# A change to a kernel

A Trainium2 kernel in Tile. Each change is traced through the code before it is run; then its result is given, and at the end why.

## The inputs

From the reference program:

~~~python
D_MODEL = 2048
BATCH = 1
SEQ = 256
DEPTH = 1
D_MIX = D_MODEL
HEAD_DIM = 64
NSA_HEADS = 16
NSA_KV_GROUPS = 2
NSA_REP = NSA_HEADS // NSA_KV_GROUPS
NSA_WIDTH = NSA_HEADS * HEAD_DIM
KV_WIDTH = NSA_KV_GROUPS * HEAD_DIM
CMP_BLOCK = 32
CMP_STRIDE = 16
CMP_HIDDEN = 256
SEL_BLOCK = 64
SEL_TOPK = 16
WINDOW = 512
Q_BLOCK = 128
FORCED_SCORE = 1.0e4
SSM_WIDTH = D_MIX - NSA_WIDTH
SSM_HEADDIM = 64
SSM_HEADS = SSM_WIDTH // SSM_HEADDIM
SSM_GROUPS = 4
SSM_REP = SSM_HEADS // SSM_GROUPS
SSM_STATE = 128
CONV_WIDTH = 4
CHUNK = 256
XBC_WIDTH = SSM_WIDTH + 2 * SSM_GROUPS * SSM_STATE
ROPE_THETA = 500000.0
ROT_DIM = HEAD_DIM // 4
N_EXPERT_GROUPS = 4
EXPERTS_PER_GROUP = 8
N_EXPERTS = N_EXPERT_GROUPS * EXPERTS_PER_GROUP
EXPERT_TOPK = 2
D_EXPERT = 512
MOE_BLOCK = 128
DEEPNORM_ALPHA = (2 * DEPTH) ** 0.25
DEEPNORM_BETA = (8 * DEPTH) ** -0.25
NORM_EPS = 1e-5
PROJ_WIDTHS = (NSA_WIDTH, 6 * KV_WIDTH, 3 * NSA_HEADS, SSM_WIDTH, XBC_WIDTH, SSM_HEADS)
~~~

The reference program's inputs, by name, type and shape:

~~~text
x: float32 [1, 256, 2048]
positions: int32 [1, 256]
w_in: float32 [1, 2048, 4928]
cmp_k_pe: float32 [1, 32, 64]
cmp_k_w1: float32 [1, 2048, 256]
cmp_k_b1: float32 [1, 256]
cmp_k_w2: float32 [1, 256, 64]
cmp_v_pe: float32 [1, 32, 64]
cmp_v_w1: float32 [1, 2048, 256]
cmp_v_b1: float32 [1, 256]
cmp_v_w2: float32 [1, 256, 64]
conv_w: float32 [1, 4, 1, 2048]
conv_b: float32 [1, 2048]
dt_bias: float32 [1, 16]
a_log: float32 [1, 16]
d_skip: float32 [1, 16]
ssm_norm_w: float32 [1, 1024]
w_out: float32 [1, 2048, 2048]
ln1_g: float32 [1, 2048]
ln1_b: float32 [1, 2048]
w_router_group: float32 [1, 2048, 4]
b_router_group: float32 [1, 4]
w_router_expert: float32 [1, 2048, 32]
b_router_expert: float32 [1, 32]
w_gate: float32 [1, 32, 2048, 512]
w_up: float32 [1, 32, 2048, 512]
w_down: float32 [1, 32, 512, 2048]
ln2_g: float32 [1, 2048]
ln2_b: float32 [1, 2048]
~~~

## The kernel

This version passes the check below. Parts that the changes do not touch are left out, as marked.

~~~python
import math
from contextlib import ExitStack
import numpy as np
import concourse.bass as bass
import concourse.tile as tile
from concourse import mybir
from concourse._compat import with_exitstack
F32 = mybir.dt.float32
F32R = mybir.dt.float32r
BF16 = mybir.dt.bfloat16
I32 = mybir.dt.int32
AF = mybir.ActivationFunctionType
OP = mybir.AluOpType
X = mybir.AxisListType.X
PSUM = bass.MemoryType.PSUM
P = 128
T = 256
D = 2048
KT = D // P
NEG = -1.0e30
ALPHA = 2.0 ** 0.25
# ... lines 22 to 25 left out
TWO_PI_2 = float(np.float32(2 * math.pi - 6.28125))
TWO_PI_3 = float(np.float32(2 * math.pi - 6.28125 - float(np.float32(2 * math.pi - 6.28125))))
MAGIC = 12582912.0
NE = 32
CAP = 64
FE = 512
# ... lines 32 to 35 left out
QS = (14, 15)
KS = 16
YN_HI, YN_LO = 17, 18
XBC = (19, 20)
XTOK = (19, 20)
EARLY, CMP = 16, 19
CW1 = ((14, 15), (17, 18))
KHL, QHL = 20, (17, 20)
DXS, U2, ZS = 14, 15, 16
# ... lines 45 to 52 stand in the diff
def block_kernel(ctx: ExitStack, tc: tile.TileContext, I: dict, out: bass.AP):
    nc = tc.nc
    pe, dve, act, pool = nc.tensor, nc.vector, nc.scalar, nc.gpsimd
    consts = ctx.enter_context(tc.tile_pool(name="consts", bufs=1))
    big = ctx.enter_context(tc.tile_pool(name="big", bufs=1))
    ps = ctx.enter_context(tc.tile_pool(name="ps", bufs=1, space=PSUM))
    ctx.enter_context(tc.manual_schedule())
# ... lines 60 to 66 stand in the diff
    w_in, w_out = I["w_in"][0], I["w_out"][0]
    x_tok = [slot(XTOK[a], f"xtok{a}") for a in range(2)]
    def load_x(c):
        for a in range(2):
            nc.sync.dma_start(x_tok[a][:, c * 512:(c + 1) * 512], I["x"][0][a * P:(a + 1) * P, c * 512:(c + 1) * 512])
    early = slot(EARLY, "early")
    w_gd = early[:, :KT * 64].rearrange("p (k c) -> p k c", c=64)
    ident = consts.tile([P, P], F32, name="ident")
    dve.memset(ident, 1.0)
    pool.affine_select(ident, ident, pattern=[[1, P]], compare_op=OP.is_equal, fill=0.0, base=0,
                       channel_multiplier=-1)
    fctx = ExitStack()
# ... lines 79 to 84 stand in the diff
    nc.scalar.dma_start(pos_i, I["positions"][0].rearrange("(a p) -> p a", p=P))
    posc_i = fr.tile([16, 1], I32, name="posc_i")
    dve.memset(posc_i, 0)
    pa = I["positions"]
    nc.scalar.dma_start(posc_i[0:15, :], bass.AP(tensor=pa.tensor, offset=pa.offset + 31, ap=[[16, 15], [1, 1]]))
    dtb = fr.tile([P, 16], F32, name="dtb")
    nega = fr.tile([P, 16], F32, name="nega")
    dsk = fr.tile([P, 16], F32, name="dsk")
    cw2v = fr.tile([P, 2, 64], F32, name="cw2v")
    off, at = {}, 0
    for n, r in rows:
        off[n] = at
        at += r
    def load_gd(c):
        r = slice(512 * c, 512 * (c + 1))
        nc.sync.dma_start(w_gd[:, 4 * c:4 * c + 4, 0:48], w_in[r, 1792:1840].rearrange("(k p) c -> p k c", p=P))
        nc.sync.dma_start(w_gd[:, 4 * c:4 * c + 4, 48:64], w_in[r, 4912:4928].rearrange("(k p) c -> p k c", p=P))
    def load_small():
# ... lines 103 to 108 stand in the diff
        nc.gpsimd.dma_start(cw2v, I["cmp_v_w2"][0].rearrange("(k p) c -> p k c", p=P))
        nc.gpsimd.dma_start(ln1[:, 0], I["ln1_g"][0].rearrange("(p k) -> p k", p=P))
        nc.gpsimd.dma_start(ln1[:, 1], I["ln1_b"][0].rearrange("(p k) -> p k", p=P))
    identb = consts.tile([P, P], BF16, name="identb")
    identr = consts.tile([P, P], F32R, name="identr")
    maskb = consts.tile([P, P], BF16, name="maskb")
    dve.memset(maskb, 0.0)
    pool.affine_select(maskb, maskb, pattern=[[-1, P]], compare_op=OP.is_ge, fill=NEG, base=0,
                       channel_multiplier=1)
    sel = consts.tile([P, 2, 64], F32, name="sel")
    dve.memset(sel, 1.0)
    for j in range(2):
        pool.affine_select(sel[:, j], sel[:, j], pattern=[[-2, 64]], compare_op=OP.is_equal, fill=0.0, base=-j,
                           channel_multiplier=1)
    tri = consts.tile([P, T], F32, name="tri")
    dve.memset(tri, 1.0)
    pool.affine_select(tri, tri, pattern=[[1, T]], compare_op=OP.is_ge, fill=0.0, base=0,
                       channel_multiplier=-1)
    cm01 = consts.tile([P, 2, 16], F32, name="cm01")
    dve.memset(cm01, 1.0)
    pool.affine_select(cm01, cm01, pattern=[[P, 2], [-16, 16]], compare_op=OP.is_ge, fill=0.0, base=-31,
                       channel_multiplier=1)
    blockm = consts.tile([P, 8], F32, name="blockm")
    dve.memset(blockm, 1.0)
    pool.affine_select(blockm, blockm, pattern=[[-16, 8]], compare_op=OP.is_ge, fill=0.0, base=0,
                       channel_multiplier=1)
    pool.affine_select(blockm, blockm, pattern=[[16, 8]], compare_op=OP.is_ge, fill=0.0, base=15,
                       channel_multiplier=-1)
    oh2 = early[:64, 1408:1440].rearrange("p (j c) -> p j c", j=2)
    dve.memset(oh2, 1.0)
    for j in range(2):
        pool.affine_select(oh2[:, j], oh2[:, j], pattern=[[-1, 16]], compare_op=OP.is_equal, fill=0.0, base=-32 * j,
                           channel_multiplier=1)
    psel2 = early[:, 1280:1408].rearrange("p (j v c) -> p j v c", j=2, v=2)
    dve.memset(psel2, 1.0)
    for j in range(2):
        pool.affine_select(psel2[:, j], psel2[:, j], pattern=[[-64, 2], [-1, 32]], compare_op=OP.is_equal, fill=0.0,
                           base=-32 * j, channel_multiplier=1)
    psel = consts.tile([P, 2, 32], F32, name="psel")
    dve.tensor_add(psel, psel2[:, 0], psel2[:, 1])
    ones = consts.tile([P, P], F32, name="ones")
    dve.memset(ones, 1.0)
    onesb = consts.tile([P, P], BF16, name="onesb")
    dve.memset(onesb, 1.0)
    strictb = consts.tile([P, P], BF16, name="strictb")
    dve.memset(strictb, 1.0)
    pool.affine_select(strictb, strictb, pattern=[[1, P]], compare_op=OP.is_gt, fill=0.0, base=0,
                       channel_multiplier=-1)
# ... lines 157 to 163 stand in the diff
    pool.iota(bi, pattern=[[1, 8]], base=0, channel_multiplier=0, allow_small_or_imprecise_dtypes=True)
    ln1 = consts.tile([P, 2, KT], F32, name="ln1")
    dve.tensor_copy(identb, ident)
    dve.tensor_copy(identr, ident)
    cmneg = consts.tile([P, 2, 16], F32, name="cmneg")
    dve.tensor_scalar(cmneg, cm01, -1.0, -NEG, op0=OP.add, op1=OP.mult)
    ohr = consts.tile([64, 16], F32R, name="ohr")
    dve.tensor_add(ohr, oh2[:, 0], oh2[:, 1])
    chunks = [("a", 1024, 320), ("kv", 1280, 512), ("q0", 0, 512), ("q1", 512, 512)]
# ... lines 173 to 177 left out
    def load(i):
# ... lines 179 to 181 left out
        src = w_out if n[0] == "o" else w_in
# ... lines 183 to 205 left out
    xh = [slot(XT_HI[h], f"xh{h}", F32R).rearrange("p (k t) -> p k t", t=T) for h in range(2)]
    xl = [slot(XT_LO[h], f"xl{h}", F32R).rearrange("p (k t) -> p k t", t=T) for h in range(2)]
    def x_t(c):
        for a in range(2):
            pt = bank("t", "p_xt")
            for k in range(4):
                pe.transpose(pt[:, k * P:(k + 1) * P], x_tok[a][:, (4 * c + k) * P:(4 * c + k + 1) * P], ident)
            ptv = pt.rearrange("p (k t) -> p k t", k=4)
            k0 = 4 * (c % 2)
            hi = xh[c // 2][:, k0:k0 + 4, a * P:(a + 1) * P]
            act.copy(hi, ptv)
            dve.tensor_tensor(xl[c // 2][:, k0:k0 + 4, a * P:(a + 1) * P], ptv, f(hi), op=OP.subtract)
    cw1 = []
    def load_cw1():
        for kv, sl in enumerate(CW1):
            src = I["cmp_k_w1" if kv == 0 else "cmp_v_w1"][0].rearrange("(k p) c -> p k c", p=P)
            tl = [slot(s, "cw1").rearrange("p (k c) -> p k c", c=256) for s in sl]
# ... lines 223 to 235 stand in the diff
        ang = fr.tile([n, cols, 2, 8], F32, name=name + "_ang")
        for j in range(8):
            dve.tensor_scalar(ang[:, :, :, j], pf.to_broadcast([n, cols, 2]), float(INV_FREQ[j]), None, op0=OP.mult)
        k = fr.tile([n, cols, 2, 8], F32, name=name + "_k")
        dve.tensor_scalar(k[:, :, 0], ang[:, :, 0], 1.0 / (2 * math.pi), 0.25, op0=OP.mult, op1=OP.add)
        dve.tensor_scalar(k[:, :, 1], ang[:, :, 1], 1.0 / (2 * math.pi), None, op0=OP.mult)
        dve.tensor_scalar(k, k, MAGIC, None, op0=OP.add)
        dve.tensor_scalar(k, k, -MAGIC, None, op0=OP.add)
        kf = k.rearrange("p a b c -> p (a b c)")
        af = ang.rearrange("p a b c -> p (a b c)")
        for c in (TWO_PI_1, TWO_PI_2, TWO_PI_3):
            dve.scalar_tensor_tensor(af, kf, -c, af, op0=OP.mult, op1=OP.add)
        dve.tensor_scalar(ang[:, :, 0], ang[:, :, 0], math.pi / 2, None, op0=OP.add)
        dve.tensor_scalar(ang, ang, 3.1415925, -3.1415925, op0=OP.min, op1=OP.max)
        act.activation(tab, ang, AF.Sin)
    def rope(dst, src, cos, sin, tmp):
        x1, x2 = src[..., 0:8], src[..., 8:16]
        dve.tensor_mul(tmp[..., 0:8], x2, sin)
        dve.tensor_mul(tmp[..., 8:16], x1, sin)
# ... lines 255 to 262 left out
    def mm(i):
# ... lines 264 to 271 left out
        if n[0] in "xz":
            for j in range(4):
                dst = pb[j // 2][:, (j % 2) * T:(j % 2 + 1) * T]
                s = slice(j * P, (j + 1) * P)
                for k in range(4):
                    kt = 4 * k4 + k
                    pe.matmul(dst, hi[:, k, s], xk(xh, kt), start=(first and k == 0 and j % 2 == 0), stop=False,
                              skip_group_check=True)
                    pe.matmul(dst, hi[:, k, s], xk(xl, kt), start=False, stop=False, skip_group_check=True)
                    pe.matmul(dst, lo[:, k, s], xk(xh, kt), start=False, stop=(last and k == 3),
                              skip_group_check=True)
        else:
            for a in range(2):
                s = slice(a * P, (a + 1) * P)
                dst = pb[a][:, :w]
# ... lines 287 to 305 left out
    acc = {}
    stats = {}
    def evac(n):
# ... lines 309 to 318 left out
        elif n == "kv":
            for a in range(2):
# ... lines 321 to 327 left out
                tmp = wk.tile([P, 2, 2, 16], F32, name="krt", tag="qrt")
# ... lines 329 to 336 left out
        elif n[0] == "q":
            for a in range(2):
# ... lines 339 to 343 left out
                tmp = wk.tile([P, 8, 16], F32, name="qrt")
                src = wk.tile([P, 8, 16], F32, name="qrs")
# ... lines 346 to 351 left out
        elif n[0] == "x":
# ... lines 353 to 357 left out
            for b in range(2):
                cts = [4 * q4 + 2 * b + j for j in range(2)]
                src = [pb[b][:, j * T:(j + 1) * T] for j in range(2)]
                dst = [xbc[q4 // 2][:, ct % 8] for ct in cts]
# ... lines 362 to 387 left out
        act.activation(gf, gf, AF.Exp, scale=-1.0)
# ... lines 389 to 394 left out
        act.activation(dneg, dneg, AF.Ln, bias=1.0)
# ... lines 396 to 411 left out
        zero = wk.tile([64, T], F32, name="zero", tag="w1")
# ... lines 413 to 450 left out
        pt = bank("t", "p_hidt")
# ... lines 452 to 537 left out
    def cmp_probs_t(g):
        pt = bank("t", "p_pct")
# ... lines 540 to 543 left out
    PR, PT = {}, {}
    def scores(h):
        g, hh = h // 8, h % 8
        pr = wk.tile([P, 2, 2, T], F32, name="pr")
        nm = wk.tile([P, 2, 2], F32, name="nm")
# ... lines 549 to 567 left out
    def probs_t(h):
        pr = PR.pop(h)
        PT[h] = wk.tile([P, 2, 384], F32, name="pT")
        for y in range(2):
            pt = bank("t", "p_pt")[:, :384]
# ... lines 573 to 576 left out
    def heads_out(hp):
# ... lines 578 to 589 left out
        pe.matmul(po, vcb[g][:, 2 * hq:2 * hq + 2].rearrange("p h d -> p (h d)"), pcT[g], start=False, stop=True,
                  skip_group_check=True)
# ... lines 592 to 598 left out
    def xs_t(j, a):
# ... lines 600 to 602 left out
        pt = bank("t", "p_xs")
# ... lines 604 to 630 left out
    def heads_y(i):
        dc, dxs, u2 = ssm.pop(("dc", i)), ssm["dxs"], ssm["u2"]
        py = bank("o", "p_y")[:, :T]
        for u in range(2):
            pe.matmul(py[64 * u:64 * u + 64, :], dxs[:, 0, 2 * i + u], dc[:, u, :T], start=True, stop=False,
                      skip_group_check=True)
        for u in range(2):
            pe.matmul(py[64 * u:64 * u + 64, P:], dxs[:, 1, 2 * i + u], dc[:, u, T:], start=False, stop=True,
                      skip_group_check=True)
# ... lines 640 to 650 left out
    def group_norm(g):
        u2 = ssm["u2"]
        if g == 0:
            yh["1"] = slot(YS_HI, "ys_hi", F32R).rearrange("p (c t) -> p c t", t=T)
            yl["1"] = slot(YS_LO, "ys_lo", F32R).rearrange("p (c t) -> p c t", t=T)
        sq = wk.tile([P, 2, T], F32, name="sq", tag="w2")
        act.activation(sq, u2[:, 2 * g:2 * g + 2], AF.Square)
        pv = bank("t", "p_var")[:, :T]
        for n in range(2):
            pe.matmul(pv, ones, sq[:, n], start=(n == 0), stop=(n == 1))
        rs = wk.tile([P, T], F32, name="rs", tag="w1")
        act.activation(rs, pv, AF.Sqrt, scale=1.0 / 256.0, bias=epsc)
        dve.reciprocal(rs, rs)
        nw0 = off["ssm_norm_w"]
        for i in (2 * g, 2 * g + 1):
            dve.scalar_tensor_tensor(u2[:, i], u2[:, i], pcol[:, nw0 + i:nw0 + i + 1], rs, op0=OP.mult, op1=OP.mult)
            act.copy(yh["1"][:, i], u2[:, i])
            dve.tensor_tensor(yl["1"][:, i], u2[:, i], f(yh["1"][:, i]), op=OP.subtract)
    def reload_x():
        for a in range(2):
# ... lines 671 to 676 stand in the diff
    at_piece(0, x_t, 1)
    at_piece(1, x_t, 2)
    at_piece(2, x_t, 3)
    at_piece(2, load_cw1)
    at_piece(2, rope_table, cs, pos_i, P, 2, "cs")
    at_piece(3, rope_table, csc, posc_i, 16, 1, "csc")
    at_piece(3, params)
    at_piece(4, cmp_blocks, 0)
    at_piece(5, cmp_blocks, 1)
    at_piece(5, gates_dt)
    at_piece(8, cmp_hidden)
    at_piece(9, cmp_gelu)
    at_piece(9, keys_t, 0)
    at_piece(9, cmp_values_rep, 0)
    at_piece(10, cmp_keys)
    at_piece(10, cmp_values, 0)
    at_piece(11, keys_t, 1)
    at_piece(11, cmp_keys_t)
    at_piece(11, decay_sums)
# ... lines 696 to 700 left out
    at_piece(19, queries_t, 1, 1)
    at_piece(20, cmp_scores, 1)
    at_piece(24, cmp_values_rep, 1)
    for h in range(16):
        at_piece(16 + h, probs_t, h)
        if h % 2:
            at_piece(17 + h, heads_out, h // 2)
    at_piece(25, cmp_values, 1)
    at_piece(25, cmp_probs_t, 1)
    for h in range(16):
        at_piece(14 + h, scores, h)
    at_piece(32, xbc_silu)
    for j in range(2):
        for a in range(2):
            at_piece(33 + j, xs_t, j, a)
    for i in range(8):
        at_piece(34 + i, decays, i)
        at_piece(36 + i, heads_y, i)
    at_piece(39, reload_x)
# ... lines 720 to 725 stand in the diff
    load_small()
    for i in range(NP):
        split(i + 2)
# ... lines 729 to 870 stand in the diff
            for u in range(2):
# ... lines 872 to 894 stand in the diff
            for u in range(2):
                s = slice(64 * u, 64 * u + 64)
                dve.tensor_scalar(S[:, a, s], S[:, a, s], wt[:, a, 2 * pr + u:2 * pr + u + 1], None, op0=OP.mult)
        pt = bank("o", "p_sw")[:, :T]
        for a in range(2):
            pe.transpose(pt[:, a * P:(a + 1) * P], S[:, a], ident)
# ... lines 901 to 933 stand in the diff
                tl = [ring["tiles"].pop((nm, 2 * pr + u, q)) for u in range(2)]
                for k in range(4):
                    kk = 4 * q + k
# ... lines 937 to 951 stand in the diff
        aT = mw.tile([P, 4, P], F32, name="aT")
        act.copy(aT, pt.rearrange("p (q s) -> p q s", q=4))
        late = None
        for c in range(4):
            tl = [ring["tiles"].pop(("d", 2 * pr + u, c)) for u in range(2)]
            py = bank("acc", "p_dn")
            for q in range(4):
# ... lines 959 to 1003 stand in the diff
        e = nc.values_load(tabi[0:1, bass.ds(b, 1)], engines=[mybir.EngineType.SP], min_val=0, max_val=NE - 1)
        indb = ov.tile([P, NE], F32, name="indb")
        dve.tensor_copy(indb, ind[:, bass.ds(b, 1), :].rearrange("p o e -> p (o e)"))
        baseb = ov.tile([P, 1], F32, name="baseb")
        dve.tensor_copy(baseb, base[:, bass.ds(b, 1)])
        S = ov.tile([P, 2, P], F32, name="oS", tag="S")
        rs = ov.tile([P, 2, 2], F32, name="ors")
        for a in range(2):
            t1 = ov.tile([P, NE], F32, name="ot1")
            dve.tensor_mul(t1, R[:, a], indb)
            dve.reduce_sum(rs[:, a, 0:1], t1, axis=X)
            dve.tensor_sub(rs[:, a, 0:1], rs[:, a, 0:1], baseb)
# ... lines 1016 to 1023 stand in the diff
        for a in range(2):
            pe.transpose(pt[:, a * P:(a + 1) * P], S[:, a], ident)
        swT = ov.tile([P, T], F32, name="oswT", tag="swT")
        act.copy(swT, pt)
        pg, pu = bank("s", "p_gate"), bank("s", "p_up")
        n = 0
        for src, pp in ((wgate, pg), (wup, pu)):
            for q in range(4):
                t = slot(n % 4, "w_o")
                n += 1
                nc.sync.dma_start(t, src[bass.ds(e, 1)].rearrange("o (p q k) f -> p (o q) (k f)", p=P, q=4)[:, q])
                t = t.rearrange("p (k f) -> p k f", f=FE)
                for k in range(4):
                    kk = 4 * q + k
                    pe.matmul(pp, xg[:, kk], t[:, k], start=(kk == 0), stop=(kk == KT - 1))
        am = ov.tile([P, FE], F32, name="oam", tag="am")
        act.activation(am, pg, AF.Silu)
        dve.tensor_mul(am, am, pu)
        pt = bank("o", "p_at")
        for q in range(4):
            pe.transpose(pt[:, q * P:(q + 1) * P], am[:, q::4], ident)
        aT = ov.tile([P, 4, P], F32, name="oaT", tag="aT")
        act.copy(aT, pt.rearrange("p (q s) -> p q s", q=4))
        for c in range(4):
            t = slot(n % 4, "w_o").rearrange("p (f d) -> p f d", f=4)
            n += 1
            nc.sync.dma_start(t, wdown[bass.ds(e, 1)].rearrange("o (p f) d -> p (o f) d", p=P)[:, :, c * 512:(c + 1) * 512])
# ... lines 1051 to 1070 stand in the diff
_INS = ['x', 'positions', 'w_in', 'cmp_k_pe', 'cmp_k_w1', 'cmp_k_b1', 'cmp_k_w2', 'cmp_v_pe', 'cmp_v_w1',
        'cmp_v_b1', 'cmp_v_w2', 'conv_w', 'conv_b', 'dt_bias', 'a_log', 'd_skip', 'ssm_norm_w', 'w_out', 'ln1_g',
        'ln1_b', 'w_router_group', 'b_router_group', 'w_router_expert', 'b_router_expert', 'w_gate', 'w_up',
        'w_down', 'ln2_g', 'ln2_b']
def kernel(**inputs):
    import concourse.bacc as bacc
    from concourse.bass_utils import run_bass_kernel_spmd
    nc = bacc.Bacc("TRN2", target_bir_lowering=False, num_devices=1)
    arrays, aps = {}, {}
# ... lines 1080 to 1088 left out
~~~

## The check

Each version is built for the chip and then run in the instruction-level simulator with its race detector on. The run must end, and the outputs must be finite and agree with the reference within bounds. A version can fail by a data race, a semaphore race, a deadlock, NaN or inf, wrong values, a read of memory that it has not written, or a refusal by the build. The simulator fills memory that was never written with NaN and refuses most reads of bytes that still belong to an earlier tile. Tile gives a tile its slot at its first write; tiles of one tag take their slots in the order in which the code first writes them, while other ready work may be reordered; a deadlock over slots is found when the kernel is built.

## Change 1, to the kernel above

~~~diff
--- before.py
+++ after.py
@@ -45,8 +45,9 @@
 YS_HI, YS_LO = 10, 11
 ACC = (12, 13)
 HP = (17, 18)
-XGS = (19, 20)
-RING = (14, 15, 16, 0, 1, 2, 3, 4, 5, 6, 7, 8, 9, 10, 11)
+RT = 19
+XGS = 19
+RING = (20, 14, 16, 15, 21, 22, 0, 1, 2, 3, 8, 9, 4, 5, 6, 7, 10, 11)
 def bcast_rows(ap, n=P):
     return bass.AP(tensor=ap.tensor, offset=ap.offset, ap=[[0, n]] + [list(d) for d in ap.ap])
 @with_exitstack
@@ -60,7 +61,10 @@
     BANKS = {"acc": 3, "s": 2, "t": 2, "o": 1}
     def bank(tag, name, dt=F32):
         return ps.tile([P, 512], dt, name=name, tag=tag, bufs=BANKS[tag])
+    extra = {}
     def slot(i, name, dt=F32):
+        if i > 20:
+            return extra[0].tile([P, 2048], dt, name=name, tag=f"s{i}")
         return big.tile([P, 2048], dt, name=name, tag=f"s{i}")
     def f(ap):
         return ap.bitcast(F32)
@@ -79,6 +83,7 @@
     fr = fctx.enter_context(tc.tile_pool(name="front", bufs=1))
     wk = fctx.enter_context(tc.tile_pool(name="fwork", bufs=2))
     prm = early[:124, 1024:1152]
+    prm2 = early[:32, 1440:1568]
     rows = [("conv_w", 64), ("conv_b", 16), ("ssm_norm_w", 8), ("cmp_k_b1", 2), ("cmp_v_b1", 2),
             ("cmp_k_pe", 16), ("cmp_v_pe", 16)]
     pos_i = fr.tile([P, 2], I32, name="pos_i")
@@ -103,6 +108,8 @@
         for n, r in rows:
             a = I[n]
             nc.sync.dma_start(prm[off[n]:off[n] + r, :], bass.AP(tensor=a.tensor, offset=a.offset, ap=[[P, r], [1, P]]))
+        for j, n in enumerate(("ln1_g", "ln1_b")):
+            nc.gpsimd.dma_start(prm2[16 * j:16 * j + 16, :], I[n][0].rearrange("(k p) -> k p", p=P))
         nc.gpsimd.dma_start(dtb, bcast_rows(I["dt_bias"][0]))
         nc.gpsimd.dma_start(nega, bcast_rows(I["a_log"][0]))
         nc.gpsimd.dma_start(dsk, bcast_rows(I["d_skip"][0]))
@@ -157,7 +164,7 @@
     epsc = consts.tile([P, 1], F32, name="epsc")
     dve.memset(epsc, EPS)
     slots = consts.tile([P, P], F32, name="slots")
-    pool.iota(slots, pattern=[[1, P]], base=0, channel_multiplier=0, allow_small_or_imprecise_dtypes=True)
+    pool.iota(slots, pattern=[[1, P]], base=1, channel_multiplier=0, allow_small_or_imprecise_dtypes=True)
     desc = consts.tile([P, NE], F32, name="desc")
     pool.iota(desc, pattern=[[-1, NE]], base=NE, channel_multiplier=0, allow_small_or_imprecise_dtypes=True)
     bi = consts.tile([P, 8], F32, name="bi")
@@ -223,13 +230,14 @@
             for h in range(2):
                 nc.sync.dma_start(tl[h], src[:, 8 * h:8 * h + 8])
             cw1.append(tl)
-    pcol = fr.tile([P, 124], F32, name="pcol")
+    pcol = fr.tile([P, 156], F32, name="pcol")
     cs = fr.tile([P, 2, 2, 8], F32, name="cs")
     csc = fr.tile([16, 1, 2, 8], F32, name="csc")
     def params():
         p_prm = bank("t", "p_prm")
         pe.transpose(p_prm[:, :124], prm, ident[:124, :124])
-        dve.tensor_copy(pcol, p_prm[:, :124])
+        pe.transpose(p_prm[:, 124:156], prm2, ident[:32, :32])
+        dve.tensor_copy(pcol, p_prm[:, :156])
     def rope_table(tab, pos, n, cols, name):
         pf = fr.tile([n, cols, 1], F32, name=name + "_pf")
         dve.tensor_copy(pf[:, :, 0], pos)
@@ -671,6 +679,40 @@
             acc[a] = slot(ACC[a], f"acc{a}")
             nc.gpsimd.dma_start(acc[a], I["x"][0][a * P:(a + 1) * P])
             stats[a] = consts.tile([P, 4, 6], F32, name=f"st{a}")
+    rt = {}
+    def load_router():
+        t = slot(RT, "rt")
+        rt["w"] = t[:, :576].rearrange("p (k c) -> p k c", c=36)
+        rt["at"] = [t[:, 576 + 512 * j:1088 + 512 * j].rearrange("p (k t) -> p k t", k=4) for j in range(2)]
+        rt["bw"] = t[:, 1600:1672].rearrange("p (v c) -> p v c", v=2)
+        rt["cw"] = t[:, 1672:1744].rearrange("p (v c) -> p v c", v=2)
+        rt["b"] = t[:, 1744:1780]
+        nc.gpsimd.dma_start(rt["w"][:, :, 0:4], I["w_router_group"][0].rearrange("(k p) c -> p k c", p=P))
+        nc.gpsimd.dma_start(rt["w"][:, :, 4:36], I["w_router_expert"][0].rearrange("(k p) c -> p k c", p=P))
+        nc.gpsimd.dma_start(rt["b"][:, 0:4], bcast_rows(I["b_router_group"][0]))
+        nc.gpsimd.dma_start(rt["b"][:, 4:36], bcast_rows(I["b_router_expert"][0]))
+    def router_weights():
+        tmp = slot(RT + 1, "rtt")[:, :576].rearrange("p (k c) -> p k c", c=36)
+        dve.tensor_tensor(tmp, rt["w"], pcol[:, 140:156, None].to_broadcast([P, KT, 36]), op=OP.mult)
+        dve.tensor_reduce(rt["bw"][:, 1], tmp.rearrange("p k c -> p c k"), axis=X, op=OP.add)
+        dve.tensor_tensor(rt["w"], rt["w"], pcol[:, 124:140, None].to_broadcast([P, KT, 36]), op=OP.mult)
+        dve.tensor_reduce(rt["bw"][:, 0], rt["w"].rearrange("p k c -> p c k"), axis=X, op=OP.add)
+    def router_sums():
+        pw = bank("t", "p_rw")[:, :72]
+        pe.matmul(pw, ones, rt["bw"].rearrange("p v c -> p (v c)"), start=True, stop=True)
+        dve.tensor_scalar(rt["cw"][:, 0], pw[:, :36], -1.0, None, op0=OP.mult)
+        dve.tensor_tensor(rt["cw"][:, 1], pw[:, 36:], rt["b"], op=OP.add)
+    def sums_t(c, a):
+        pt = bank("t", "p_at")
+        for k in range(4):
+            pe.transpose(pt[:, k * P:(k + 1) * P], acc[a][:, c * 512 + k * P:c * 512 + (k + 1) * P], ident)
+        (dve.tensor_copy if a else act.copy)(rt["at"][a], pt.rearrange("p (k t) -> p k t", k=4))
+    def router(c, a):
+        if c == 0 and a == 0:
+            rt["lg"] = bank("s", "p_lg")[:, :72].rearrange("p (a c) -> p a c", a=2)
+        for k in range(4):
+            pe.matmul(rt["lg"][:, a], rt["at"][a][:, k], rt["w"][:, 4 * c + k],
+                      start=(c == 0 and k == 0 and a == 0), stop=(c == 3 and k == 3), skip_group_check=True)
     fill = {}
     def at_piece(i, fn, *args):
         fill.setdefault(i, []).append((fn, args))
@@ -720,6 +762,38 @@
     at_piece(43, z_silu)
     for g in range(4):
         at_piece(44 + g, group_norm, g)
+    at_piece(45, load_router)
+    at_piece(49, router_weights)
+    at_piece(50, router_sums)
+    for c in range(3):
+        for a in range(2):
+            at_piece(50 + 2 * c, sums_t, c, a)
+            at_piece(51 + 2 * c, router, c, a)
+    wgate, wup, wdown = I["w_gate"][0], I["w_up"][0], I["w_down"][0]
+    items = []
+    for pr in range(NE // 2):
+        for nm, src in (("g", wgate), ("u", wup)):
+            items += [(nm, src, 2 * pr + u, q) for q in range(4) for u in range(2)]
+        items += [("d", wdown, 2 * pr + u, c) for c in range(4) for u in range(2)]
+    items += [("row", "ln2_g"), ("row", "ln2_b")]
+    ring = {"next": 0, "tiles": {}}
+    def ring_load(n=1):
+        for i in range(ring["next"], min(ring["next"] + n, len(items))):
+            it = items[i]
+            t = slot(RING[i % len(RING)], "w" + it[0])
+            if it[0] == "row":
+                nc.sync.dma_start(t, bcast_rows(I[it[1]][0]))
+                ring["tiles"][it] = t
+                continue
+            nm, src, e, q = it
+            if nm == "d":
+                t = t.rearrange("p (f d) -> p f d", f=4)
+                nc.sync.dma_start(t, src[e].rearrange("(p f) d -> p f d", p=P)[:, :, q * 512:(q + 1) * 512])
+            else:
+                nc.sync.dma_start(t, src[e].rearrange("(p q k) f -> p q (k f)", p=P, q=4)[:, q])
+                t = t.rearrange("p (k f) -> p k f", f=FE)
+            ring["tiles"][nm, e, q] = t
+        ring["next"] += n
     x_t(0)
     split(0)
     split(1)
@@ -729,142 +803,106 @@
         mm(i)
         for fn, args in fill.get(i, []):
             fn(*args)
-    fctx.close()
-    wgate, wup, wdown = I["w_gate"][0], I["w_up"][0], I["w_down"][0]
-    items = []
-    for pr in range(NE // 2):
-        for nm, src in (("g", wgate), ("u", wup)):
-            items += [(nm, src, 2 * pr + u, q) for q in range(4) for u in range(2)]
-        items += [("d", wdown, 2 * pr + u, c) for c in range(4) for u in range(2)]
-    items[10:10] = [("row", "ln1_g"), ("row", "ln1_b")]
-    items += [("row", "ln2_g"), ("row", "ln2_b")]
-    ring = {"next": 0, "tiles": {}}
-    def ring_load():
-        i = ring["next"]
-        if i >= len(items):
-            return
-        ring["next"] = i + 1
-        it = items[i]
-        t = slot(RING[i % len(RING)], "w" + it[0])
-        if it[0] == "row":
-            nc.sync.dma_start(t, bcast_rows(I[it[1]][0]))
-            ring["tiles"][it] = t
-            return
-        nm, src, e, q = it
-        if nm == "d":
-            t = t.rearrange("p (f d) -> p f d", f=4)
-            nc.sync.dma_start(t, src[e].rearrange("(p f) d -> p f d", p=P)[:, :, q * 512:(q + 1) * 512])
-        else:
-            nc.sync.dma_start(t, src[e].rearrange("(p q k) f -> p q (k f)", p=P, q=4)[:, q])
-            t = t.rearrange("p (k f) -> p k f", f=FE)
-        ring["tiles"][nm, e, q] = t
-    for _ in range(len(RING)):
-        ring_load()
-    hpm = {}
-    gb1 = [ring["tiles"].pop(("row", n)) for n in ("ln1_g", "ln1_b")]
+        if i == 50:
+            fctx.close()
+            extra[0] = ctx.enter_context(tc.tile_pool(name="extra", bufs=1))
+            mo = ctx.enter_context(tc.tile_pool(name="moe", bufs=1))
+            mw = ctx.enter_context(tc.tile_pool(name="mwork", bufs=1))
+            gb1 = mo.tile([8, 512], F32, name="gb1")
+            for j, n in enumerate(("ln1_g", "ln1_b")):
+                nc.gpsimd.dma_start(gb1[4 * j:4 * j + 4], I[n][0].rearrange("(c d) -> c d", c=4))
+            ring_load(4)
+        if i == 51:
+            ring_load(2)
+    ring_load(len(RING) - 6)
+    hpm = {a: slot(HP[a], f"hp{a}").rearrange("p (k q) -> p k q", q=P) for a in range(2)}
+    dve.tensor_scalar(gb1, gb1, ALPHA, None, op0=OP.mult)
     def norm_stats(a, st):
-        mv = mw.tile([P, 2], F32, name="mv")
+        mv = mo.tile([P, 2], F32, name=f"mv{a}")
         dve.bn_aggr(mv, st)
-        rstd = mw.tile([P, 1], F32, name="rstd")
+        rstd = mo.tile([P, 1], F32, name=f"rstd{a}")
         act.activation(rstd, mv[:, 1:2], AF.Sqrt, bias=epsc)
         dve.reciprocal(rstd, rstd)
         return mv, rstd
-    fin_stats = stats
-    mo = ctx.enter_context(tc.tile_pool(name="moe", bufs=1))
-    mw = ctx.enter_context(tc.tile_pool(name="mwork", bufs=2))
-    w_r = mo.tile([P, KT, 36], F32, name="w_r")
-    b_r = mo.tile([P, 36], F32, name="b_r")
-    nc.gpsimd.dma_start(w_r[:, :, 0:4], I["w_router_group"][0].rearrange("(p k) c -> p k c", p=P))
-    nc.gpsimd.dma_start(w_r[:, :, 4:36], I["w_router_expert"][0].rearrange("(p k) c -> p k c", p=P))
-    nc.gpsimd.dma_start(b_r[:, 0:4], bcast_rows(I["b_router_group"][0]))
-    nc.gpsimd.dma_start(b_r[:, 4:36], bcast_rows(I["b_router_expert"][0]))
     lg = mo.tile([P, 2, 36], F32, name="lg")
-    rsel = mo.tile([P, 36], F32, name="rsel")
-    dve.tensor_add(rsel, ident[:, 0:36], ident[:, 64:100])
-    lgT = mo.tile([P, T], F32, name="lgT")
-    dve.memset(lgT, 0.0)
+    ms = []
     for a in range(2):
-        hpm[a] = slot(HP[a], f"hp{a}").rearrange("p (k q) -> p k q", q=P)
-        mv, rstd = norm_stats(a, fin_stats[a])
-        for c in range(4):
-            dve.tensor_scalar(hpm[a][:, 4 * c:4 * c + 4].rearrange("p k q -> p q k"),
-                              acc[a].rearrange("p (q k) -> p q k", k=KT)[:, :, 4 * c:4 * c + 4],
-                              mv[:, 0:1], rstd, op0=OP.subtract, op1=OP.mult)
-    plg = bank("s", "p_lg")[:, :T]
-    hts = []
-    def h_t(j):
-        pt = bank("acc" if j % 2 else "t", "p_ht").rearrange("p (k t) -> p k t", k=2)
-        for k in range(2):
-            for a in range(2):
-                pe.transpose(pt[:, k, a * P:(a + 1) * P], hpm[a][:, 2 * j + k], ident)
-        hT = mw.tile([P, 2, T], F32, name="hT", bufs=3)
-        kk = 2 * j
-        act.activation(hT[:, 0], pt[:, 0], AF.Identity, scale=ln1[:, 0, kk:kk + 1], bias=ln1[:, 1, kk:kk + 1])
-        dve.tensor_scalar(hT[:, 1], pt[:, 1], ln1[:, 0, kk + 1:kk + 2], ln1[:, 1, kk + 1:kk + 2], op0=OP.mult, op1=OP.add)
-        hts.append(hT)
-    def router(j):
-        for k in range(2):
-            pe.matmul(plg[64 * k:64 * k + 36], w_r[:, 2 * j + k], hts[j][:, k], start=(j == 0), stop=(j == 7),
-                      skip_group_check=True)
-    for j in range(10):
-        if j < 8:
-            h_t(j)
-        if j >= 2:
-            router(j - 2)
-    for k in range(2):
-        (act.copy if k else dve.tensor_copy)(lgT[64 * k:64 * k + 36], plg[64 * k:64 * k + 36])
-    plt = bank("s", "p_lt")[:, :72].rearrange("p (a c) -> p a c", a=2)
+        sums_t(3, a)
+        router(3, a)
+        ms.append(norm_stats(a, stats[a]))
     for a in range(2):
-        pe.matmul(plt[:, a], lgT[:, a * P:(a + 1) * P], rsel, start=True, stop=True)
-    dve.tensor_tensor(lg, plt, b_r[:, None, :].to_broadcast([P, 2, 36]), op=OP.add)
+        mv, rstd = ms[a]
+        dve.scalar_tensor_tensor(lg[:, a], rt["cw"][:, 0], mv[:, 0:1], rt["lg"][:, a], op0=OP.mult, op1=OP.add)
+    for a in range(2):
+        mv, rstd = ms[a]
+        dve.scalar_tensor_tensor(lg[:, a], lg[:, a], rstd, rt["cw"][:, 1], op0=OP.mult, op1=OP.add)
+    mv, rstd = ms[0]
+    for c in range(4):
+        pool.tensor_scalar(hpm[0][:, 4 * c:4 * c + 4].rearrange("p k q -> p q k"),
+                           acc[0].rearrange("p (q k) -> p q k", k=KT)[:, :, 4 * c:4 * c + 4],
+                           mv[:, 0:1], rstd, op0=OP.subtract, op1=OP.mult)
+    mv, rstd = ms[1]
+    nmr = mo.tile([P, 1], F32, name="nmr")
+    pool.tensor_scalar(nmr, mv[:, 0:1], -1.0, rstd, op0=OP.mult, op1=OP.mult)
+    for c in range(4):
+        act.activation(hpm[1][:, 4 * c:4 * c + 4].rearrange("p k q -> p q k"),
+                       acc[1].rearrange("p (q k) -> p q k", k=KT)[:, :, 4 * c:4 * c + 4], AF.Identity, scale=rstd,
+                       bias=nmr)
+    RES = {}
+    def res_rows(j, tag="acc"):
+        RES[j] = bank(tag, "p_row")
+        pe.matmul(RES[j], ident[:8, j:j + 1].to_broadcast([8, P]), gb1, start=True, stop=True)
+    def residual(j):
+        p = RES.pop(j)
+        c = j % 4
+        for a in range(2):
+            s = slice(512 * c, 512 * c + 512)
+            if j < 4:
+                dve.tensor_tensor(acc[a][:, s].rearrange("p (q k) -> p q k", k=KT),
+                                  hpm[a].rearrange("p k q -> p q k")[:, 32 * c:32 * c + 32],
+                                  p.rearrange("p (q k) -> p q k", k=KT), op=OP.mult)
+            else:
+                dve.tensor_tensor(acc[a][:, s], acc[a][:, s], p, op=OP.add)
+    for j in range(3):
+        res_rows(j)
     def small_t(name, shape, dt_=F32):
         return mo.tile([P] + list(shape), dt_, name=name)
-    def first_max(vals, n, name):
-        m = small_t(name + "_m", [2])
-        dve.reduce_max(m, vals, axis=X)
-        oh = small_t(name + "_oh", [2, n])
-        dve.tensor_tensor(oh, vals, m[:, :, None].to_broadcast([P, 2, n]), op=OP.is_equal)
-        dve.tensor_tensor(oh, oh, desc[:, None, :n].to_broadcast([P, 2, n]), op=OP.mult)
-        fm = small_t(name + "_f", [2])
-        dve.reduce_max(fm, oh, axis=X)
-        dve.tensor_tensor(oh, oh, fm[:, :, None].to_broadcast([P, 2, n]), op=OP.is_equal)
-        return m, oh
-    mg, ohg = first_max(lg[:, :, 0:4], 4, "grp")
-    eg = small_t("eg", [2, 4])
-    dve.tensor_tensor(eg, lg[:, :, 0:4], mg[:, :, None].to_broadcast([P, 2, 4]), op=OP.subtract)
-    act.activation(eg, eg, AF.Exp)
-    dve.tensor_scalar(ohg, ohg, -1.0, -NEG, op0=OP.add, op1=OP.mult)
+    mg = small_t("mg", [2])
+    dve.reduce_max(mg, lg[:, :, 0:4], axis=X)
+    key4 = small_t("key4", [2, 4])
+    for a in range(2):
+        dve.scalar_tensor_tensor(key4[:, a], lg[:, a, 0:4], mg[:, a:a + 1], desc[:, :4], op0=OP.is_equal, op1=OP.mult)
+    kg = small_t("kg", [2])
+    dve.reduce_max(kg, key4, axis=X)
+    dve.tensor_tensor(key4, key4, kg[:, :, None].to_broadcast([P, 2, 4]), op=OP.not_equal)
     el = small_t("el", [2, NE])
     for a in range(2):
-        dve.tensor_tensor(el[:, a].rearrange("p (g e) -> p g e", g=4), lg[:, a, 4:36].rearrange("p (g e) -> p g e", g=4),
-                          ohg[:, a, :, None].to_broadcast([P, 4, 8]), op=OP.add)
-    m1, oh1 = first_max(el, NE, "top1")
-    dve.scalar_tensor_tensor(el.rearrange("p a e -> p (a e)"), oh1.rearrange("p a e -> p (a e)"), 4 * NEG,
-                             el.rearrange("p a e -> p (a e)"), op0=OP.mult, op1=OP.add)
-    m2, oh2_ = first_max(el, NE, "top2")
-    M = small_t("M", [2, NE])
+        dve.scalar_tensor_tensor(el[:, a].rearrange("p (g e) -> p g e", g=4), key4[:, a, :, None].to_broadcast([P, 4, 8]),
+                                 NEG, lg[:, a, 4:36].rearrange("p (g e) -> p g e", g=4), op0=OP.mult, op1=OP.add)
+    top = small_t("top", [2, 8])
+    key = small_t("key", [2, NE])
+    above = small_t("above", [2, NE])
+    topk = small_t("topk", [2, 8])
     Mb = small_t("Mb", [2, NE], BF16)
-    dve.tensor_add(Mb, oh1, oh2_)
-    dve.tensor_add(M, oh1, oh2_)
+    for a in range(2):
+        dve.max(top[:, a], el[:, a])
+    for a in range(2):
+        dve.scalar_tensor_tensor(key[:, a], el[:, a], top[:, a, 1:2], desc, op0=OP.is_ge, op1=OP.mult)
+        dve.tensor_scalar(above[:, a], el[:, a], top[:, a, 1:2], 64.0, op0=OP.is_gt, op1=OP.mult)
+    dve.tensor_add(key, key, above)
+    for a in range(2):
+        dve.max(topk[:, a], key[:, a])
+    for a in range(2):
+        dve.tensor_scalar(Mb[:, a], key[:, a], topk[:, a, 1:2], None, op0=OP.is_ge)
     prk = bank("s", "p_rk")[:, :96].rearrange("p (a e) -> p a e", a=3)
     pe.matmul(prk[:, 0], strictb, Mb[:, 0], start=True, stop=True)
     pe.matmul(prk[:, 1], onesb, Mb[:, 0], start=True, stop=False)
     pe.matmul(prk[:, 1], strictb, Mb[:, 1], start=False, stop=True)
     pe.matmul(prk[:, 2], onesb, Mb[:, 0], start=True, stop=False)
     pe.matmul(prk[:, 2], onesb, Mb[:, 1], start=False, stop=True)
-    gg = small_t("gg", [2])
-    dve.reduce_sum(gg, eg, axis=X)
-    dve.reciprocal(gg, gg)
-    r2 = small_t("r2", [2])
-    dve.tensor_sub(r2, m2, m1)
-    act.activation(r2, r2, AF.Exp)
     R = small_t("R", [2, NE])
-    dve.scalar_tensor_tensor(R, prk[:, 0:2], 1.0, M, op0=OP.add, op1=OP.mult)
-    dve.tensor_scalar(R, R, -1.0, None, op0=OP.add)
-    cnt = small_t("cnt", [NE])
-    dve.tensor_copy(cnt, prk[:, 2])
-    wt = small_t("wt", [2, NE])
-    XG, SEL, SW = {}, {}, {}
+    dve.scalar_tensor_tensor(R, prk[:, 0:2], 1.0, Mb, op0=OP.add, op1=OP.mult)
+    SEL, SW = {}, {}
     def one_hots(pr):
         S = mw.tile([P, 2, P], F32, name="S")
         for a in range(2):
@@ -872,23 +910,19 @@
                 dve.tensor_scalar(S[:, a, 64 * u:64 * u + 64], slots[:, :CAP], R[:, a, 2 * pr + u:2 * pr + u + 1], None,
                                   op0=OP.is_equal)
         SEL[pr] = S
-    def gather(dst, S, act_every=2):
-        for c in range(4):
-            pg = bank("t", "p_g")
-            for k in range(4):
-                for a in range(2):
-                    pe.matmul(pg[:, k * P:(k + 1) * P], hpm[a][:, 4 * c + k], S[:, a], start=(a == 0), stop=(a == 1))
-            for k in range(4):
-                kk = 4 * c + k
-                if k % 2:
-                    act.activation(dst[:, kk], pg[:, k * P:(k + 1) * P], AF.Identity, scale=ln1[:, 0, kk:kk + 1],
-                                   bias=ln1[:, 1, kk:kk + 1])
-                else:
-                    dve.tensor_scalar(dst[:, kk], pg[:, k * P:(k + 1) * P], ln1[:, 0, kk:kk + 1],
-                                      ln1[:, 1, kk:kk + 1], op0=OP.mult, op1=OP.add)
-    def gather_pair(pr):
-        XG[pr] = slot(XGS[pr % 2], "xg").rearrange("p (k s) -> p k s", s=P)
-        gather(XG[pr], SEL[pr])
+    def gather(dst, S, c):
+        pg = bank("t", "p_g")
+        for k in range(4):
+            for a in range(2):
+                pe.matmul(pg[:, k * P:(k + 1) * P], hpm[a][:, 4 * c + k], S[:, a], start=(a == 0), stop=(a == 1))
+        for k in range(4):
+            kk = 4 * c + k
+            if k % 2:
+                act.activation(dst[:, kk], pg[:, k * P:(k + 1) * P], AF.Identity, scale=ln1[:, 0, kk:kk + 1],
+                               bias=ln1[:, 1, kk:kk + 1])
+            else:
+                dve.tensor_scalar(dst[:, kk], pg[:, k * P:(k + 1) * P], ln1[:, 0, kk:kk + 1],
+                                  ln1[:, 1, kk:kk + 1], op0=OP.mult, op1=OP.add)
     def weights_t(pr):
         S = SEL.pop(pr)
         for a in range(2):
@@ -901,33 +935,73 @@
         swT = mw.tile([P, T], F32, name="swT")
         act.copy(swT, pt)
         SW[pr] = swT
-    def combine(swT, ys, c):
+    def combine(swT, ys, c, fin=None):
         s = slice(c * 512, (c + 1) * 512)
         for a in range(2):
             pc = bank("acc", "p_co")
             pe.matmul(pc, swT[:, a * P:(a + 1) * P], ys, start=True, stop=True)
             dve.tensor_add(acc[a][:, s], acc[a][:, s], pc)
+            if fin:
+                dve.bn_stats(fin[a][:, c], acc[a][:, s])
+    wt = small_t("wt", [2, NE])
+    cnt = small_t("cnt", [NE])
+    def weights():
+        eg = small_t("eg", [2, 4])
+        dve.tensor_tensor(eg, lg[:, :, 0:4], mg[:, :, None].to_broadcast([P, 2, 4]), op=OP.subtract)
+        act.activation(eg, eg, AF.Exp)
+        r2 = small_t("r2", [2])
+        dve.tensor_sub(r2, top[:, :, 1], top[:, :, 0])
+        act.activation(r2, r2, AF.Exp)
+        gg = small_t("gg", [2])
+        dve.reduce_sum(gg, eg, axis=X)
+        wa = small_t("wa", [2])
+        dve.tensor_scalar(wa, r2, 1.0, None, op0=OP.add)
+        dve.tensor_mul(wa, wa, gg)
+        dve.reciprocal(wa, wa)
+        wb = small_t("wb", [2])
+        dve.tensor_mul(wb, wa, r2)
+        dve.tensor_sub(wa, wa, wb)
+        for a in range(2):
+            dve.tensor_scalar(wt[:, a], el[:, a], top[:, a, 0:1], wa[:, a:a + 1], op0=OP.is_equal, op1=OP.mult)
+            dve.scalar_tensor_tensor(wt[:, a], wt[:, a], wb[:, a:a + 1], Mb[:, a], op0=OP.add, op1=OP.mult)
+    tabi = small_t("tabi", [9], I32)
+    ind = small_t("ind", [8, NE])
+    base = small_t("base", [8])
+    def block_table():
+        nb = small_t("nb", [NE])
+        nb2 = small_t("nb2", [NE])
+        dve.tensor_scalar(nb, cnt, float(CAP) + 0.5, None, op0=OP.is_gt)
+        dve.tensor_scalar(nb2, cnt, float(CAP + P) + 0.5, None, op0=OP.is_gt)
+        dve.tensor_add(nb, nb, nb2)
+        dve.memset(nb2, 0.0)
+        end = small_t("end", [NE])
+        dve.tensor_tensor_scan(end, nb, nb2, 0.0, op0=OP.add, op1=OP.add)
+        beg = small_t("beg", [NE])
+        dve.tensor_sub(beg, end, nb)
+        tmp = small_t("indt", [8, NE])
+        bib = bi[:, :, None].to_broadcast([P, 8, NE])
+        dve.tensor_tensor(ind, beg[:, None, :].to_broadcast([P, 8, NE]), bib, op=OP.is_le)
+        dve.tensor_tensor(tmp, end[:, None, :].to_broadcast([P, 8, NE]), bib, op=OP.is_gt)
+        dve.tensor_mul(ind, ind, tmp)
+        tab = small_t("tab", [9])
+        dve.tensor_tensor(tmp, ind, desc[:, None, :].to_broadcast([P, 8, NE]), op=OP.mult)
+        dve.reduce_max(tab[:, 0:8], tmp, axis=X)
+        dve.tensor_scalar(tab[:, 0:8], tab[:, 0:8], -1.0, float(NE), op0=OP.mult, op1=OP.add)
+        dve.tensor_scalar(tab[:, 0:8], tab[:, 0:8], float(NE - 1), None, op0=OP.min)
+        dve.tensor_copy(tab[:, 8:9], end[:, NE - 1:NE])
+        dve.tensor_copy(tabi, tab)
+        dve.tensor_tensor(tmp, ind, beg[:, None, :].to_broadcast([P, 8, NE]), op=OP.mult)
+        dve.reduce_sum(base, tmp, axis=X)
+        dve.tensor_sub(base, bi, base)
+        dve.tensor_scalar(base, base, float(P), float(CAP), op0=OP.mult, op1=OP.add)
+    st2 = {a: mo.tile([P, 4, 6], F32, name=f"st2{a}") for a in range(2)}
     one_hots(0)
-    gather_pair(0)
-    wa = small_t("wa", [2])
-    dve.tensor_scalar(wa, r2, 1.0, None, op0=OP.add)
-    dve.reciprocal(wa, wa)
-    dve.tensor_mul(wa, wa, gg)
-    wb = small_t("wb", [2])
-    dve.tensor_mul(wb, wa, r2)
-    dve.tensor_tensor(oh1, oh1, wa[:, :, None].to_broadcast([P, 2, NE]), op=OP.mult)
-    dve.tensor_tensor(oh2_, oh2_, wb[:, :, None].to_broadcast([P, 2, NE]), op=OP.mult)
-    dve.tensor_add(wt, oh1, oh2_)
-    for t in gb1:
-        act.activation(t, t, AF.Copy, scale=ALPHA)
-    for a in range(2):
-        v = acc[a].rearrange("p (q k) -> p q k", k=KT)
-        pool.tensor_tensor(v, hpm[a].rearrange("p k q -> p q k"), gb1[0].rearrange("p (q k) -> p q k", k=KT), op=OP.mult)
-        pool.tensor_tensor(acc[a], acc[a], gb1[1], op=OP.add)
-    ring_load()
-    ring_load()
+    dve.tensor_copy(cnt, prk[:, 2])
+    xg = slot(XGS, "xg").rearrange("p (k s) -> p k s", s=P)
+    gather(xg, SEL[0], 0)
+    gather(xg, SEL[0], 1)
+    LASTP = NE // 2 - 1
     for pr in range(NE // 2):
-        xg = XG.pop(pr)
         pg, pu = bank("s", "p_gate"), bank("s", "p_up")
         for nm, pp in (("g", pg), ("u", pu)):
             for q in range(4):
@@ -937,15 +1011,29 @@
                     for u in range(2):
                         pe.matmul(pp[64 * u:64 * u + 64, :], xg[:, kk, 64 * u:64 * u + 64], tl[u][:, k],
                                   start=(kk == 0), stop=(kk == KT - 1), skip_group_check=True)
-                ring_load()
-                ring_load()
+                ring_load(2)
+                if pr == 0 and nm == "g" and q < 2:
+                    gather(xg, SEL[0], q + 2)
+                if pr == 0 and nm == "u":
+                    residual(q)
+                    res_rows(3 if q == 0 else q + 3)
+        if pr == 0:
+            weights()
+            block_table()
+            residual(4)
+            residual(5)
+            residual(6)
+            res_rows(7)
+            residual(7)
         am = mw.tile([P, FE], F32, name="am")
         act.activation(am, pg, AF.Silu)
         dve.tensor_mul(am, am, pu)
         weights_t(pr)
-        if pr + 1 < NE // 2:
+        if pr < LASTP:
             one_hots(pr + 1)
-            gather_pair(pr + 1)
+            xg = slot(XGS, "xg").rearrange("p (k s) -> p k s", s=P)
+            for c in range(4):
+                gather(xg, SEL[pr + 1], c)
         pt = bank("o", "p_at")
         for q in range(4):
             pe.transpose(pt[:, q * P:(q + 1) * P], am[:, q::4], ident)
@@ -959,45 +1047,14 @@
                 for u in range(2):
                     pe.matmul(py[64 * u:64 * u + 64, :], aT[:, q, 64 * u:64 * u + 64], tl[u][:, q], start=(q == 0),
                               stop=(q == 3), skip_group_check=True)
-            ring_load()
-            ring_load()
-            ys = mw.tile([P, 512], F32, name="ys")
+            ring_load(2)
+            ys = mw.tile([P, 512], F32, name="ys", bufs=2)
             act.copy(ys, py)
             if late:
                 combine(*late)
-            late = (SW[pr], ys, c)
+            late = (SW[pr], ys, c, st2 if pr == LASTP else None)
         combine(*late)
         SW.pop(pr)
-    nb = small_t("nb", [NE])
-    nb2 = small_t("nb2", [NE])
-    dve.tensor_scalar(nb, cnt, float(CAP) + 0.5, None, op0=OP.is_gt)
-    dve.tensor_scalar(nb2, cnt, float(CAP + P) + 0.5, None, op0=OP.is_gt)
-    dve.tensor_add(nb, nb, nb2)
-    zero = small_t("zero", [NE])
-    dve.memset(zero, 0.0)
-    end = small_t("end", [NE])
-    dve.tensor_tensor_scan(end, nb, zero, 0.0, op0=OP.add, op1=OP.add)
-    beg = small_t("beg", [NE])
-    dve.tensor_sub(beg, end, nb)
-    ind = small_t("ind", [8, NE])
-    tmp = small_t("indt", [8, NE])
-    bib = bi[:, :, None].to_broadcast([P, 8, NE])
-    dve.tensor_tensor(ind, beg[:, None, :].to_broadcast([P, 8, NE]), bib, op=OP.is_le)
-    dve.tensor_tensor(tmp, end[:, None, :].to_broadcast([P, 8, NE]), bib, op=OP.is_gt)
-    dve.tensor_mul(ind, ind, tmp)
-    tab = small_t("tab", [9])
-    dve.tensor_tensor(tmp, ind, desc[:, None, :].to_broadcast([P, 8, NE]), op=OP.mult)
-    dve.reduce_max(tab[:, 0:8], tmp, axis=X)
-    dve.tensor_scalar(tab[:, 0:8], tab[:, 0:8], -1.0, float(NE), op0=OP.mult, op1=OP.add)
-    dve.tensor_scalar(tab[:, 0:8], tab[:, 0:8], float(NE - 1), None, op0=OP.min)
-    dve.tensor_copy(tab[:, 8:9], end[:, NE - 1:NE])
-    tabi = small_t("tabi", [9], I32)
-    dve.tensor_copy(tabi, tab)
-    base = small_t("base", [8])
-    dve.tensor_tensor(tmp, ind, beg[:, None, :].to_broadcast([P, 8, NE]), op=OP.mult)
-    dve.reduce_sum(base, tmp, axis=X)
-    dve.tensor_sub(base, bi, base)
-    dve.tensor_scalar(base, base, float(P), float(CAP), op0=OP.mult, op1=OP.add)
     nblk = nc.values_load(tabi[0:1, 8:9], min_val=0, max_val=NBLK)
     ov = mw
     with tc.For_i(0, nblk, 1) as b:
@@ -1016,8 +1073,9 @@
             dve.tensor_mul(t1, wt[:, a], indb)
             dve.reduce_sum(rs[:, a, 1:2], t1, axis=X)
             dve.tensor_scalar(S[:, a], slots, rs[:, a, 0:1], None, op0=OP.is_equal)
-        xg = slot(XGS[0], "oxg").rearrange("p (k s) -> p k s", s=P)
-        gather(xg, S)
+        xg = slot(XGS, "oxg").rearrange("p (k s) -> p k s", s=P)
+        for c in range(4):
+            gather(xg, S, c)
         for a in range(2):
             dve.tensor_scalar(S[:, a], S[:, a], rs[:, a, 1:2], None, op0=OP.mult)
         pt = bank("o", "p_sw")[:, :T]
@@ -1051,20 +1109,18 @@
             py = bank("acc", "p_dn")
             for q in range(4):
                 pe.matmul(py, aT[:, q], t[:, q], start=(q == 0), stop=(q == 3))
-            ys = ov.tile([P, 512], F32, name="oys", tag="ys")
+            ys = ov.tile([P, 512], F32, name="oys", tag="ys", bufs=2)
             act.copy(ys, py)
-            combine(swT, ys, c)
+            combine(swT, ys, c, st2)
     gb = [ring["tiles"].pop(("row", n)) for n in ("ln2_g", "ln2_b")]
+    ms = [norm_stats(a, st2[a]) for a in range(2)]
     for a in range(2):
-        st = mw.tile([P, 4, 6], F32, name="st")
-        for c in range(4):
-            dve.bn_stats(st[:, c], acc[a][:, c * 512:(c + 1) * 512])
-        mv, rstd = norm_stats(a, st)
-        nmr = mw.tile([P, 1], F32, name="nmr")
-        dve.scalar_tensor_tensor(nmr, mv[:, 0:1], -1.0, rstd, op0=OP.mult, op1=OP.mult)
+        mv, rstd = ms[a]
+        nm2 = mo.tile([P, 1], F32, name=f"nm2{a}")
+        dve.scalar_tensor_tensor(nm2, mv[:, 0:1], -1.0, rstd, op0=OP.mult, op1=OP.mult)
         for c in range(4):
             s = slice(c * 512, (c + 1) * 512)
-            act.activation(acc[a][:, s], acc[a][:, s], AF.Identity, scale=rstd, bias=nmr)
+            act.activation(acc[a][:, s], acc[a][:, s], AF.Identity, scale=rstd, bias=nm2)
             dve.tensor_mul(acc[a][:, s], acc[a][:, s], gb[0][:, s])
             (pool.tensor_tensor if c % 2 else dve.tensor_tensor)(acc[a][:, s], acc[a][:, s], gb[1][:, s], op=OP.add)
             nc.sync.dma_start(out[0][a * P:(a + 1) * P, s], acc[a][:, s])
~~~

### Trace

1. The diff, in order.
- Constants: `RT = 19`, `XGS = 19` (one slot instead of two), and `RING` grows to 18 entries with 20, 21 and 22. Slots above 20 come from the `extra` pool.
- Front: `prm2` is `early[:32, 1440:1568]`, `pcol` has 156 columns, and `slots` starts at 1.
- Router: `load_router`, `router_weights`, `router_sums`, `sums_t` and `router` use slots 19 and 20, "t" banks, and one "s" bank that stays open.
- `items` and `ring_load(n)` move before the piece loop. The ln1 rows leave `items`; the ln2 rows stay at its end.
- `fctx.close()` and the new pools move to `i == 50`. `mw` has bufs=1, with `ys` at 2.
- `hpm`, `residual`, the top-2 code, `weights`, `block_table` and `st2` are rewritten.
- The overflow loop keeps its own weight slots, uses one `xg`, and passes `st2`. The final norm uses `st2`.

2. Front parameters. `early` already holds columns up to 1024 (`w_gd`), 1024:1152 (`prm`), 1280:1408 (`psel2`) and 1408:1440 (`oh2`), so 1440:1568 overlaps no printed view. The second transpose writes `p_prm[:, 124:156]`, and one copy reads all 156 columns after both. The two transposes do not accumulate, so the clearing of bits does no harm.

3. Router algebra. `sums_t` puts d = 128*(4c+k)+p on partition p. `rt["w"]` is loaded as `(k p) c -> p k c`, and pcol columns 124..155 hold ln1 in the same order. The logit is rstd*(acc·gw - mean*sum(gw)) + sum(bw) + bias, which the two `scalar_tensor_tensor` loops form. Does the second token half lose its sum in the shared bank? Only `c == 0 and k == 0 and a == 0` has start. By the Trainium skill's PSUM page, a later group on disjoint columns finds its bits clear and overwrites, so both halves add up correctly.

4. Top-2 and slots. R is now rank+1 for selected tokens and 0 otherwise; `slots` runs 1..128, so R=0 matches nothing. In the overflow, `base` is 64 + 128*(b-beg), and R-base of 1..128 is matched. `key` has distinct positive values (desc 32..1, plus 64 above the second maximum), so `topk[:, a, 1:2]` selects exactly two. Values agree with the old meaning.

5. `xg` in one slot. For pair 0, chunks 0 and 1 are gathered before the loop, chunk 2 after gate q=0 and chunk 3 after gate q=1. Gate q=2 first reads chunk 2 and q=3 chunk 3, so writes come first. Later pairs gather the new tile after the last up matmul of the old. The earlier tile of slot 19, `rt`, is last read when `lg` is formed, before `xg` is written. No cycle here.

6. PSUM tags. `res_rows(0..2)` take the three "acc" banks. In the up loop `residual(q)` frees one before `res_rows` takes 3, 4, 5, 6; then 4, 5 and 6 are consumed before 7 is taken. `py` comes after. `prk` in "s" is last read by the `cnt` copy, before `pg, pu`. The counts close.

7. Work tiles. `S`, with bufs=1, is popped and transposed in `weights_t(pr)` before `one_hots(pr + 1)`. `ys` needs two: ys0 is combined at c=1, before ys2 is written at c=2. `mv0` and `rstd0` of the second `norm_stats` follow every read of the first pair. These close.

8. Space, in bytes per partition: big 21*8192 = 172032; extra 16384; mw 1024+1024+2048+2048+4096+320 = 10560; mo about 7392; printed consts about 5728. Total about 212096 against about 208 KiB. It fits by under 1 KiB on printed lines; unprinted const tiles, if any, cannot be counted.

9. The ring, run by hand. Each pair adds 8 gate, 8 up and 8 down items: 24*16 = 384, so the ln2 rows are items 384 and 385. Loads begin with 4 + 2 + 12 = 18 items. Each of 12 steps per pair pops two tiles, issues their matmuls, then calls `ring_load(2)`. Item 18 goes to RING[0] = 20, whose tile (item 0) was just consumed. Middle trip: item 200 goes to RING[2] = 16, after item 182. This order holds throughout.

10. Last trip. 18 + 2*183 = 384, so step 184 of 192 loads the two rows. 384 % 18 = 6 and 385 % 18 = 7. RING is (20, 14, 16, 15, 21, 22, 0, 1, ...), so `ln2_g` goes to slot 0 and `ln2_b` to slot 1. They stay in `ring["tiles"]` until `gb = [ring["tiles"].pop(("row", n)) ...]`, which stands after the overflow loop, and are read by `dve.tensor_mul(..., gb[0][:, s])` and the following add.

11. Who else takes slots 0 and 1 meanwhile? The `For_i` body has `t = slot(n % 4, "w_o")` with n = 0, 1, ..., hence tags s0, s1, s2, s3. The `big` pool has bufs=1. The first DMA into `w_o` with n=0 needs slot 0, held by the ln2_g tile, whose release depends on the multiply after the loop. That multiply needs the loop finished, because it comes after it and works on `acc`, which the loop's `combine` updates. So the load waits for a read that waits for the load.

12. Did the old ring do the same? It had 386 items before the ln2 rows (with two ln1 rows) and 15 slots: 386 % 15 = 11 and 387 % 15 = 12, giving slots 8 and 9. The overflow's 0..3 did not touch them. The new length and order move the rows onto slots 0 and 1. Does `nblk` = 0 save it? The body is still scheduled when the kernel is built, and slots are handed out there, whatever the trip count.

13. Weighing. Space is tight and the early `fctx.close()` depends partly on unprinted lines, but neither shows a fault. The slot cycle of steps 10 and 11 is certain on every schedule and is met in the build, before any value is computed. The forecast is a deadlock over slots 0 and 1 between the ln2 rows and the overflow weights.

Verdict before the run: it deadlocks (chance of passing: 4 in 100).

### Result

The version deadlocked.

~~~text
DeadlockException: Deadlock detected!
Tile w_o_8597 (needed by I-8493, BassTileLoopBlock from kernel.py::1060) is waiting for a slot of tag 's0' of pool 'big' (bufs=1); all of that tag's slots are held by wrow_8348.
If the tiles on a line above must be live at the same time, raise bufs= for their tag or give some of them another tag.
  line 1141, in kernel: with tile.TileContext(nc) as tc:
~~~

## Trying a fix

Steps 10 and 11 found this: `wrow_8348`, which the message has holding tag 's0', is the `ln2_g` row, and `w_o_8597` is the overflow's first weight tile. The overflow weights must avoid slots 0 and 1; moving them leaves the new `RING` order untouched.

~~~diff
--- before.py
+++ after.py
@@ -1088,5 +1088,5 @@
         for src, pp in ((wgate, pg), (wup, pu)):
             for q in range(4):
-                t = slot(n % 4, "w_o")
+                t = slot(2 + n % 4, "w_o")
                 n += 1
                 nc.sync.dma_start(t, src[bass.ds(e, 1)].rearrange("o (p q k) f -> p (o q) (k f)", p=P, q=4)[:, q])
@@ -1104,5 +1104,5 @@
         act.copy(aT, pt.rearrange("p (q s) -> p q s", q=4))
         for c in range(4):
-            t = slot(n % 4, "w_o").rearrange("p (f d) -> p f d", f=4)
+            t = slot(2 + n % 4, "w_o").rearrange("p (f d) -> p f d", f=4)
             n += 1
             nc.sync.dma_start(t, wdown[bass.ds(e, 1)].rearrange("o (p f) d -> p (o f) d", p=P)[:, :, c * 512:(c + 1) * 512])
~~~

The overflow weights now take slots 2 to 5. Their last ring tiles are items 368, 369, 372 and 373, all below 384 and consumed by the last pair before the loop, so no later read holds them. The rows keep slots 0 and 1, and the space total is unchanged. The remaining risk is a second fault that the deadlock hid: a value fault in the router or residual code. Chance of passing: 77 in 100.

The patched version passed the check.

The run confirms the cure for the check: the build gets past the loop block, and the values agree, though the patched version was not run on a chip. No order is added and four weight slots remain, so nothing of the change is given up. "must avoid slots 0 and 1" is too strong: a `RING` order that moves the rows off slots 0 to 3 would also part them. No other printed place needs mending.

## Why change 1 failed

What decides the case is whether the last read of a slot's holder must itself wait for the code that wants the slot. With bufs=1 a tag has one slot, and it is freed only after the holder's last use. The message agrees: it gives `bufs=1` and has `wrow_8348` still holding tag 's0'. Before the change only the remainders protected the fixed numbers in `slot(n % 4, "w_o")`: they kept the rows off slots 0 to 3.

On a chip. The build stops while the instructions are being ordered, so no program exists and nothing reaches a chip.

The trace in hindsight. Steps 10 and 11 decided it: the remainders 6 and 7 hold, and so does the wait on slot 0. Step 12 recounts correctly, and its claim that the trip count does not help agrees with a stop on the loop block at build. Step 8's total of 212096 bytes adds up and leaves about 700, but left-out lines could hold further tiles, and step 13 says that the early `fctx.close()` also depends on such lines. The pass of the patched version, which keeps those lines, settles both for the check, along with the router, top-2, bank and work-tile closures of steps 2 to 7.

To carry over. When a change alters the length or order of a slot ring or of its item list, recompute the remainder of every item that outlives the ring, and compare its slot with the slots that later code takes by fixed number before that item's last read.
